# A change to a kernel

A Trainium2 kernel in Tile. Each change is traced through the code before it is run; then its result is given, and at the end why.

## The inputs

From the reference program:

~~~python
D_MODEL = 1024
BATCH = 1
SEQ = 1024
DEPTH = 1
CHUNK = 64
MIX_WIDTH = D_MODEL
RET_WIDTH = MIX_WIDTH // 2
RWKV_WIDTH = MIX_WIDTH - RET_WIDTH
RET_HEADS = 4
RET_HEAD_DIM = RET_WIDTH // RET_HEADS
RWKV_HEAD_DIM = 64
RWKV_HEADS = RWKV_WIDTH // RWKV_HEAD_DIM
DECAY_LORA = 64
AAA_LORA = 64
GATE_LORA = 128
RWKV_COLS = 3 * RWKV_WIDTH + DECAY_LORA + AAA_LORA + GATE_LORA
IN_COLS = 4 * RET_WIDTH + RWKV_COLS
N_GROUPS = 4
EXPERTS_PER_GROUP = 8
N_EXPERTS = N_GROUPS * EXPERTS_PER_GROUP
TOP_K = 2
D_EXPERT = 512
MOE_BLOCK = 128
ROPE_BASE = 10000.0
NORM_EPS = 1e-6
RET_GN_EPS = 1e-5
RWKV_GN_EPS = 64e-5
MLA_HEADS = 8
MLA_Q_LORA = 256
MLA_KV_LORA = 128
MLA_NOPE_DIM = 64
MLA_ROPE_DIM = 32
MLA_V_DIM = 64
ROPE_THETA = 10000.0
Q_BLOCK = 128
SC_DIM = 256
SC_WIDTH = 3
SSD_HEADS = 4
SSD_HEAD_DIM = 64
SSD_GROUPS = 2
SSD_STATE = 128
SSD_CONV_WIDTH = 4
SSD_CHUNK = 128
FFN_DIM = 2816
FFN_CONV_WIDTH = 3
MLA_QK_DIM = MLA_NOPE_DIM + MLA_ROPE_DIM
D_IN = sum(IN_WIDTHS)
def setup_inputs(seed=0):
    out = dict(first_inputs(seed))
    for name, value in second_inputs(seed + 1).items():
        if name != "x":
            out[name + "_2"] = value
    return out
def setup_inputs(seed=0):
    import zlib
    import numpy as np
    out = dict(_drawn_inputs(seed))
    spreads = {}
    factors = {'rwkv_k_k': 2.984,
     'b_route_group': 3.036,
     'norm_mix_post_2': 3.482,
     'norm_ffn_pre_2': 3.415,
     'norm_ffn_post_2': 17.771,
     'mla_q_norm_2': 8.0,
     'mla_kv_norm_2': 8.0,
     'ssd_conv_b_2': 3.513,
     'ssd_d_2': 49.375,
     'ssd_norm_2': 23.698,
     'ffn_conv_b_2': 3.478}
    for name, (base, spread) in spreads.items():
        noise = np.random.default_rng([zlib.crc32(name.encode()), seed]).standard_normal(out[name].shape)
        drawn = base * np.exp(spread * noise) if base else spread * noise
        out[name] = __import__('jax').numpy.asarray(drawn.astype(out[name].dtype))
    for name, factor in factors.items():
        out[name] = (out[name] * factor).astype(out[name].dtype)
    return out
~~~

## The kernel

This version passes the check below. Parts that the changes do not touch are left out, as marked.

~~~python
import math
from contextlib import ExitStack
import numpy as np
import concourse.bacc as bacc
import concourse.bass as bass
import concourse.tile as tile
from concourse import mybir
from concourse.bass_utils import run_bass_kernel_spmd
from concourse.masks import make_identity
F32 = mybir.dt.float32
F32R = mybir.dt.float32r
BF = mybir.dt.bfloat16
# ... lines 13 to 17 left out
P = 128
D = 1024
S = 1024
# ... lines 21 to 23 left out
def rsqrt(K, out, x):
    K.nc.gpsimd.tensor_tensor(out, x, K.mhalf.to_broadcast(list(x.shape)), op=OP.pow)
# ... lines 26 to 32 left out
    def __call__(self, name, bufs=1, space=None):
# ... lines 34 to 58 left out
        self.slots, self.n = [], 0
# ... lines 60 to 62 left out
    def tile(self, shape, dt, name, bufs):
        p, n = self.slots[self.n % bufs]
        self.n += 1
        return p.tile(shape, dt, name=name, bufs=n)
# ... lines 67 to 70 left out
def host1(i):
# ... lines 72 to 81 left out
    up = np.block([[f["rwkv_w_up"][0], pad], [pad, f["rwkv_a_up"][0]]])
    o["lora_up"] = np.ascontiguousarray(up.reshape(P, 2, 4, P).transpose(2, 0, 1, 3)).reshape(4, P, 256)
# ... lines 84 to 115 left out
    o["final_gain"] = f["final_norm_gain"].reshape(1, D)
# ... lines 117 to 119 left out
FD, FB = 2816, 22
QC = {"pre": 0, "qn": 8, "kvn": 10, "sc": 11, "cw": 17, "cb": 41, "sn": 47, "fpre": 49, "fw": 57, "fb": 189}
NQC = 233
def host2(i):
# ... lines 124 to 136 left out
    hd = [np.concatenate([nope[:, :, h], rp[:, :, h], sw[:, :, h]] if h % 2 == 0 else
                         [rp[:, :, h], sw[:, :, h], nope[:, :, h]], axis=-1) for h in range(8)]
    o["w2_q"] = np.ascontiguousarray(np.stack(hd, axis=2).reshape(2, P, 1024).transpose(1, 0, 2)).reshape(P, 2048)
# ... lines 140 to 150 left out
    o["mix_post"], o["ffn_post"] = f["norm_mix_post"], f["norm_ffn_post"]
    o["w2_out"] = f["w_out"][0]
    o["ffn_up"] = np.ascontiguousarray(f["ffn_w_up"][0].reshape(8, P, 2 * FB, P).transpose(2, 1, 0, 3)).reshape(2 * FB, P, 1024)
    o["ffn_down"] = f["ffn_w_down"][0]
    return o
HD, C = 64, 64
NB, NJ = 2, 2
# ... lines 158 to 162 left out
def row_scale(K, pool, sums, n, eps, name, engine=None):
    m = pool.tile(list(sums.shape), F32, name=name + "_m")
    (engine or K.nc.vector).tensor_scalar(m, sums, 1.0 / n, eps, op0=OP.mult, op1=OP.add)
    r = pool.tile(list(sums.shape), F32, name=name + "_r")
    rsqrt(K, r, m)
    return r
def split_in(nc, pool, raw, bufs, name="w"):
    hi = pool.tile(list(raw.shape), F32R, name=name + "hi", bufs=bufs)
# ... lines 171 to 174 left out
def split_w(nc, pool, raw, bufs, name="w"):
    hi = pool.tile(list(raw.shape), F32R, name=name + "hi", bufs=bufs)
    lo = pool.tile(list(raw.shape), F32R, name=name + "lo", bufs=bufs)
# ... lines 178 to 180 left out
def row_sums(nc, pool, rows, name="ss", junk="junk", bufs=1):
    ss = pool.tile([P, len(rows)], F32, name=name)
    for i, x in enumerate(rows):
        nc.scalar.activation(pool.tile([P, D], F32, name=junk, bufs=bufs), x, AF.Square, accum_out=ss[:, i:i + 1])
    return ss
def normed_T(nc, tc, K, load, gains, xhi, xlo, pool, ps, G=2, between=lambda q: None, scales=None, xbufs=4,
             names=("junk", "xn"), behind=None):
    V = nc.vector
    scales = scales or (lambda rows: row_scale(K, pool, row_sums(nc, pool, rows, junk=names[0], bufs=xbufs if names[0] == names[1] else 1), D, EPS, "nr"))
    for q in range(NT // G):
        with ExitStack() as ctx:
            if q and behind:
                ctx.enter_context(tc.issue_after(behind[-1].ins))
            rows = load(range(G * q, G * q + G))
        r = scales(rows)
        xn = []
        for i in range(G):
            y = pool.tile([P, D], F32, name=names[1], bufs=xbufs)
# ... lines 199 to 204 left out
        s = slice(q * G * P, (q + 1) * G * P)
# ... lines 206 to 216 left out
def scaled_T(nc, K, tiles, xhi, xlo, pool, ps, then=lambda t: None):
    for t, (x, r) in enumerate(tiles):
        s = slice(t * P, (t + 1) * P)
        dg = pool.tile([P, P], F32, name="diag")
        nc.vector.tensor_scalar(dg, K.ident, r, None, op0=OP.mult)
# ... lines 222 to 236 left out
    def tile(self, shape, dt, name):
        self.n += 1
        t = self.bank[:, self.n % 2, 0:math.prod(shape[1:])]
        ax = "abc"[:len(shape) - 1]
        return t.rearrange("p (%s) -> p %s" % (" ".join(ax), " ".join(ax)), **dict(zip(ax, shape[1:])))
def mixers1(tc, K, a, mixd, after):
    nc = tc.nc
    V, A, G = nc.vector, nc.scalar, nc.gpsimd
# ... lines 245 to 268 left out
    with tc.tile_pool(name="m1n", bufs=2) as np_, tc.tile_pool(name="m1p", bufs=2, space=PSUM) as ps:
        def load(t):
            x = np_.tile([P, D], F32, name="x", bufs=8)
            nc.sync.dma_start(x, a["x"][t * P:(t + 1) * P])
            return x
        normed_T(nc, tc, K, lambda ts: [load(t) for t in ts], pc[:, 0:8], xhi, xlo, np_, ps, between=lambda q: ws.ahead(2))
# ... lines 275 to 308 left out
    G.affine_select(eye16, eye16, pattern=[[1, 16], [-1, 16]], compare_op=OP.is_equal, fill=0.0, base=0,
                    channel_multiplier=0)
    rkvd = K.dr.tile([14, P, S], F32, name="rkvd")
    vd = K.dr.tile([4, P, 2 * S], F32, name="vd")
    lasts = cp.tile([P, 14], F32, name="lasts")
    def rows_of(b, hf):
        hi, lo = split_w(nc, ww, ws.get(), 4)
        s = slice(hf * 512, (hf + 1) * 512)
# ... lines 317 to 350 left out
    def retention(h):
# ... lines 352 to 358 left out
        for t in range(NT):
# ... lines 360 to 364 left out
            ts_ = slice(t * P, (t + 1) * P)
            p = pj.tile([P, 512], F32, name="pj")
            for k in range(8):
                hi, lo = w[k // 2]
                cs = slice((k % 2) * 512, (k % 2 + 1) * 512)
# ... lines 370 to 433 left out
    def factors(g, q, lup):
        T5 = lambda name, bufs=1: tp.tile([P, NB, T], F32, name=name, bufs=bufs)
        ts_ = slice(q * T, (q + 1) * T)
# ... lines 437 to 462 left out
        for b in range(NB):
            hp = NB * g + b
            A.activation(L[:, b], p[:, 0, b], AF.Tanh, scale=0.5, bias=dc[:, 14 + hp:15 + hp])
            A.activation(tha[:, b], p[:, 1, b], AF.Tanh, scale=0.5, bias=dc[:, 18 + hp:19 + hp])
# ... lines 467 to 489 left out
        for b in range(NB):
            hp = NB * g + b
            A.activation(kp[:, b], tha[:, b], AF.Identity, scale=dc[:, 26 + hp:27 + hp], bias=dc[:, 22 + hp:23 + hp])
            V.scalar_tensor_tensor(kk[:, b], k[:, b], col("kk", hp), p[:, b], op0=OP.mult, op1=OP.mult)
        G.tensor_tensor(kp, kp, k, op=OP.mult)
# ... lines 495 to 500 left out
        for c in range(NC):
            for h in range(2):
                nc.tensor.matmul(p[hs[h], c:c + 1], c4(r)[hs[h], c], K.ones_col[hs[h]], start=True, stop=True)
        bon = lp.tile([P, NC], F32, name="bon")
        V.tensor_copy(bon, p)
        V.scalar_tensor_tensor(kk, tha, 1.0, kk, op0=OP.add, op1=OP.mult)
        BK = tp.tile([P, NC, 2, C], F32, name="BK")
        for h in range(2):
            V.scalar_tensor_tensor(BK[hs[h], :, h, :], c4(kk)[hs[h]], 0.5, c4(L)[hs[h]], op0=OP.mult, op1=OP.mult)
            G.tensor_tensor(BK[hs[h], :, 1 - h, :], c4(kp)[hs[h]], c4(L)[hs[h]], op=OP.mult)
# ... lines 511 to 514 left out
        for c in range(NC):
            for h in range(2):
                nc.tensor.matmul(ps2[h][:, c, :], BK[hs[h], c], AR[hs[h], c], start=True, stop=True)
# ... lines 518 to 521 left out
        for c in range(NC):
            for h in range(2):
                o = hs[1 - h]
                nc.tensor.matmul(p[hs[h], c, :], GR[o, c, h, 0, :], UV[o, c, h, :], start=True, stop=True)
# ... lines 526 to 533 left out
    Q = [slice(32 * q, 32 * q + 32) for q in range(4)]
    hs = [slice(64 * h, 64 * h + 64) for h in range(2)]
# ... lines 536 to 599 left out
    def chain(f, XT, S0):
# ... lines 601 to 612 left out
        for j in range(NJ):
            zs = gv[:, j]
            if not none or j:
# ... lines 616 to 618 left out
                for b in range(NB):
                    for h in range(2):
                        nc.tensor.matmul(z[hs[h], b], f["AR"][hs[h], b * NJ + j, 0, :], St[j][hs[h], b, :],
# ... lines 622 to 624 left out
            for b in range(NB):
                for h in range(2):
                    nc.tensor.matmul(u[hs[h], b], XT[hs[h], b * NJ + j, :], gv[hs[h], j, b], start=True, stop=True)
            V.tensor_copy(UV[hs[0], j, :, 0], u[hs[0]])
            A.activation(UV[hs[1], j, :, 1], u[hs[1]], AF.Copy)
            s = pch.tile([P, NB, C], F32, name="ch")
            for b in range(NB):
                for h in range(2):
                    c = b * NJ + j
                    nc.tensor.matmul(s[hs[h], b], f["BKt"][:, c, 64 * h:64 * h + 64], f["UV"][:, c, h, :],
# ... lines 635 to 642 left out
    def post(g, q, f, lup, St):
        ts_ = slice(q * T, (q + 1) * T)
# ... lines 645 to 647 left out
        for c in range(NC):
            b, j = divmod(c, NJ)
            for h in range(2):
                nc.tensor.matmul(yp[hs[h], c, :], f["AR"][hs[h], c, 1, :], St[j][hs[h], b, :], start=(c == 0), stop=False,
                                 skip_group_check=True)
        for c in range(NC):
            for h in range(2):
                nc.tensor.matmul(yp[hs[h], c, :], f["GR"][:, c, h, 1, :], f["UV"][:, c, h, :], start=False, stop=(c == NC - 1),
                                 skip_group_check=True)
        m = lp.tile([P, NC], F32, name="ym")
        V.tensor_reduce(m, yp, axis=AX.X, op=OP.add)
# ... lines 659 to 664 left out
        V.tensor_reduce(vr, sq, axis=AX.X, op=OP.add)
# ... lines 666 to 671 left out
        G.tensor_tensor(y, y, sq, op=OP.add)
        gp = pi.tile([P, NB, 2, C], F32, name="pi")
        for b in range(NB):
            for h in range(2):
                for j in range(NJ):
                    nc.tensor.matmul(gp[hs[j], b, h], lup[:, b, 256 + 64 * h:320 + 64 * h], sg[:, j * C:(j + 1) * C],
                                     start=True, stop=True)
        gt = tp.tile([P, NB, 2, C], F32, name="ysq")
        A.activation(gt, gp, AF.Copy)
# ... lines 681 to 686 left out
        for j in range(NJ):
            t0 = q * T + j * C
            nc.sync.dma_start(mixd[b:b + NB, :, t0:t0 + C].rearrange("b (h d) t -> d b h t", h=2), gt[hs[j]])
    NQ, NG = S // T, 4 // NB
# ... lines 691 to 704 left out
    def stage1(s):
        g, q = divmod(s, NQ)
        if q == 0:
            lup = lp.tile([P, NB, 384], F32, name="lup", bufs=2)
            for b in range(NB):
                hp = NB * g + b
                nc.sync.dma_start(lup[:, b, 0:256], a["lora_up"][hp])
                nc.sync.dma_start(lup[:, b, 256:384], a["g_up"][:, hp * 128:(hp + 1) * 128])
# ... lines 713 to 722 left out
        with tc.high_priority(offset=PRI):
# ... lines 724 to 744 left out
class Out1:
    def __init__(self, tc, K, a, mixd):
        self.tc, self.K, self.a, self.mixd = tc, K, a, mixd
        self.s_h, self.s_w = Scope(tc, "right"), Scope(tc, "right")
        self.n = 0
    def begin(self):
        nc, a = self.tc.nc, self.a
        self.h = [self.s_h("h%d" % t).tile([P, D], F32, name="h") for t in range(NT)]
        wp = self.s_w("o1w")
        self.whi = wp.tile([P, 8, D], F32R, name="whi")
        self.wlo = wp.tile([P, 8, D], F32R, name="wlo")
# ... lines 756 to 762 left out
    def product(self, t, pp, name):
# ... lines 764 to 767 left out
        load = nc.sync.dma_start(m, self.mixd[:, :, t * P:(t + 1) * P].rearrange("c p t -> p c t"))
        if t >= NT - 3:
            with self.tc.issue_after(load.ins):
# ... lines 771 to 774 left out
        for c in range(2):
            cs = slice(c * 512, (c + 1) * 512)
# ... lines 777 to 786 left out
    def rest(self, xnd, xd, lg, wst):
        tc, nc, K, a = self.tc, self.tc.nc, self.K, self.a
        V, A, G = nc.vector, nc.scalar, nc.gpsimd
        self.wst = wst
        with ExitStack() as ctx:
# ... lines 792 to 800 left out
            g2 = cp.tile([P, D], F32, name="g2")
            nc.sync.dma_start(g2, a["norm2"].to_broadcast([P, D]))
# ... lines 803 to 806 left out
            br = cp.tile([P, 36], F32, name="br")
            nc.sync.dma_start(br, a["b_route"].to_broadcast([P, 36]))
            V.tensor_tensor(wr, wr, g2c[:, :, None].to_broadcast([P, 8, 36]), op=OP.mult)
            def route(t):
# ... lines 811 to 822 left out
                xn = rp.tile([P, D], F32, name="xn")
                A.activation(xn, h, AF.Square, accum_out=ss)
                r = row_scale(K, rp, ss, D, EPS, "n2")
# ... lines 826 to 830 left out
            todo = list(range(NT))
# ... lines 832 to 839 left out
            self.s_h.close()
            return more_weights(tc, wst, self.stored.ins)
NE, NG, EPG, DE = 32, 4, 8, 512
MPRI = 200
SLOTS = 96
# ... lines 845 to 868 left out
def moe(tc, K, a, xn, lg, w12, yd, wst, s_m, then):
# ... lines 870 to 875 left out
    V = nc.vector
# ... lines 877 to 883 left out
        V.tensor_reduce(mx, src, axis=AX.X, op=OP.max)
# ... lines 885 to 888 left out
        V.tensor_reduce(m, e, axis=AX.X, op=OP.max)
# ... lines 890 to 892 left out
    ge, gs, gp = tl([NT, NG], "ge"), tl([NT], "gs"), tl([NT], "gp")
# ... lines 894 to 908 left out
    C = tl([NT, NE], "C", BF)
# ... lines 910 to 945 left out
        V.tensor_scalar(f, pt, 0.0, 8192.0, op0=OP.is_equal, op1=OP.mult)
        V.scalar_tensor_tensor(out_s, pt, -1.0, f, op0=OP.add, op1=OP.add)
        V.tensor_scalar(out_g, out_s, 1, None, op0=OP.logical_shift_right)
# ... lines 949 to 954 left out
    V.tensor_reduce(gs, ge, axis=AX.X, op=OP.add)
    V.reciprocal(gp, gs)
    V.tensor_sub(e2, v2, v1)
    nc.scalar.activation(e2, e2, AF.Exp)
    V.tensor_scalar(wsum, e2, 1.0, None, op0=OP.add)
    V.reciprocal(wsum, wsum)
    V.tensor_mul(w12[:, :, 0], wsum, gp)
    V.tensor_mul(w12[:, :, 1], w12[:, :, 0], e2)
    mx = tl([1], "mxc")
    V.tensor_reduce(mx, cnt, axis=AX.X, op=OP.max)
    over_i = K.keep.tile([P, 1], I32, name="over_i")
    V.tensor_scalar(over_i, mx, float(SLOTS), None, op0=OP.is_gt)
# ... lines 967 to 971 left out
    def expert(xg, idx_g, idx_s, get, nye, last=False):
# ... lines 973 to 1001 left out
        def up():
# ... lines 1003 to 1015 left out
            hd = act.tile([SLOTS, 512], F32, name="hd", bufs=1)
            with tc.high_priority(offset=MPRI):
                nc.scalar.activation(hd, pg, AF.Silu)
                V.tensor_mul(hd, hd, pu)
            st["h"] = hd
        def down():
            p = ps.tile([P, 4, SLOTS], F32, name="mtr")
            for k in range(4):
                nc.tensor.transpose(p[:, k, :], st["h"][:, k::4], K.ident[:SLOTS, :SLOTS])
            hhi, hlo = (act.tile([P, 7, SLOTS], F32R, name="x" + n)[:, 0:4] if last else
                        act.tile([P, 4, SLOTS], F32R, name="h" + n, bufs=1) for n in ("hi", "lo"))
            with tc.high_priority(offset=MPRI):
                nc.scalar.activation(hhi, p, AF.Copy)
                V.tensor_sub(hlo, p, hhi.bitcast(F32))
            py = ps.tile([SLOTS, 1024], F32, name="py", bufs=1)
            for k in range(4):
                hi, lo = split("d", k)
                for c in range(2):
                    mm3(nc, py[:, c * 512:(c + 1) * 512], hhi[:, k, :], hlo[:, k, :],
                        hi[:, c * 512:(c + 1) * 512], lo[:, c * 512:(c + 1) * 512], k == 0, k == 3)
            y = act.tile([SLOTS, D], F32, name="ye", bufs=nye)
            if last:
                V.tensor_copy(y[:, 0:512], py[:, 0:512])
                nc.scalar.activation(y[:, 512:], py[:, 512:], AF.Copy)
            else:
                nc.scalar.activation(y, py, AF.Copy)
            return nc.gpsimd.indirect_dma_start(
                out=yd, out_offset=bass.IndirectOffsetOnAxis(ap=idx_s, axis=0), in_=y, in_offset=None,
                bounds_check=2 * S - 1, oob_is_err=False)
        return gather, xT, up, down
    NX = 2
    xgs = [act.tile([SLOTS, D], F32, name="xg%d" % i, bufs=1) for i in range(NX)]
# ... lines 1048 to 1074 left out
    with tc.If(over > 0):
# ... lines 1076 to 1091 left out
        V.tensor_reduce(nbs, nbf, axis=AX.X, op=OP.add)
        V.tensor_copy(nb, nbs)
        xg = act.tile([SLOTS, D], F32, name="xgo")
# ... lines 1095 to 1122 left out
    V, A = nc.vector, nc.scalar
# ... lines 1124 to 1133 left out
    V.tensor_scalar(n, n, 12582912.0, None, op0=OP.add)
    V.tensor_scalar(n, n, 12582912.0, None, op0=OP.subtract)
# ... lines 1136 to 1157 left out
    V = nc.vector
    e, s, s2, q = (t[:, i] for i in range(4))
    V.scalar_tensor_tensor(e, x, -1.0, x, op0=OP.mult, op1=OP.min)
    nc.scalar.activation(e, e, AF.Exp)
    V.tensor_scalar(s, e, 2.0, None, op0=OP.add)
# ... lines 1163 to 1170 left out
    V.tensor_scalar(e, x, 0.0, None, op0=OP.max)
    V.scalar_tensor_tensor(out, q, 2.0, e, op0=OP.mult, op1=OP.add)
ROWS = 4
def first_loads(tc, a, xd, pc):
# ... lines 1175 to 1186 left out
    fg = p.tile([P, D], F32, name="fg")
    tc.nc.sync.dma_start(fg, a["final_gain"].to_broadcast([P, D]))
    h = [p.tile([P, D], F32, name="h%d" % t) for t in range(ROWS)]
# ... lines 1190 to 1192 left out
def block2(tc, K, a, w12, yd, xd, out, wt, fg, h, s_f):
    nc = tc.nc
    V, A, G = nc.vector, nc.scalar, nc.gpsimd
# ... lines 1196 to 1206 left out
    G.memset(cs[64:128, 1], 1.0)
    yss = qp.tile([P, NT], F32, name="yss")
    xp = s_x("m2x")
    xhi = xp.tile([P, 8, S], F32R, name="xhi")
    xlo = xp.tile([P, 8, S], F32R, name="xlo")
    pj = s_t("m2pj", 4, PSUM)
    up = s_t("m2ut")
    tm0 = up.tile([P, NT, 452], F32, name="tm0")
    ssq = up.tile([P, NT, 2], F32, name="ssq")
    w0 = wt
    ss1 = cp.tile([P, NT], F32, name="ss1")
    with tc.tile_pool(name="m2n", bufs=2) as np_, tc.tile_pool(name="m2np", bufs=2, space=PSUM) as ps:
        def rows(t):
            y = np_.tile([P, 2, D], F32, name="yc", bufs=4)
            src = yd[t * 256:(t + 1) * 256].rearrange("(p k) d -> p k d", k=2)
            for c in ((slice(0, 1), slice(1, 2)) if t == 0 else (slice(0, 2),)):
                nc.sync.dma_start(y[:, c], src[:, c])
            if t < ROWS:
                x = h[t]
            else:
                x = np_.tile([P, D], F32, name="h", bufs=NT - ROWS)
                nc.sync.dma_start(x, xd[t * P:(t + 1) * P])
            for k in range(2):
                V.scalar_tensor_tensor(x, y[:, k], w12[:, t, k:k + 1], x, op0=OP.mult, op1=OP.add)
            junk = lambda: np_.tile([P, D], F32, name="junk", bufs=1)
            A.activation(junk(), x, AF.Square, accum_out=ss1[:, t:t + 1])
            u = y[:, 0]
            (G if t > 1 else V).tensor_tensor(u, x, fg, op=OP.mult)
            ss2 = np_.tile([P, 1], F32, name="ss2")
            A.activation(junk(), u, AF.Square, accum_out=ss2)
            nc.sync.dma_start(xd[t * P:(t + 1) * P], u)
            m = np_.tile([P, 1], F32, name="m12")
            G.tensor_scalar(m, ss1[:, t:t + 1], EPS / D, EPS * EPS, op0=OP.mult, op1=OP.add)
            G.tensor_scalar(ss2, ss2, 1.0 / D, None, op0=OP.mult)
            G.tensor_tensor(m, m, ss2, op=OP.add)
            r = np_.tile([P, 1], F32, name="r12")
            rsqrt(K, r, m)
            return u, r
        def by_token(t):
            ts_ = slice(t * P, (t + 1) * P)
            p = pj.tile([P, 452], F32, name="pj")
            for k in range(8):
                mm3(nc, p, xhi[:, k, ts_], xlo[:, k, ts_], *w0[k], k == 0, k == 7)
            A.activation(tm0[:, t], p, AF.Copy)
            junk = up.tile([P, 384], F32, name="junk")
            A.activation(junk[:, 0:256], tm0[:, t, 0:256], AF.Square, accum_out=ssq[:, t, 0:1])
            A.activation(junk[:, 256:384], tm0[:, t, 256:384], AF.Square, accum_out=ssq[:, t, 1:2])
        scaled_T(nc, K, (rows(t) for t in range(NT)), xhi, xlo, np_, ps, by_token)
    r1 = row_scale(K, cp, ss1, D, EPS, "fn")
    s_f.close()
    s_v = Scope(tc, "right")
    y_cs = s_v("m2v").tile([P, 4, S], F32, name="y_cs")
    y_cv, y_sd = y_cs[:, 0:2], y_cs[:, 2:4]
    ty = s_v("m2y").tile([P, 4 * S], F32, name="tm_y")
    tm = ty[:, 0:NT * 452].rearrange("p (t c) -> p t c", c=452)
    y_at = ty.rearrange("p (k s) -> p k s", k=4)
    s_s = Scope(tc, "right")
    zz = y_sd
    sp = s_s("m2s")
    s_w = Scope(tc, "right")
    wraw = s_w("m2wr")
    ws = Stream(wraw, [([P, 1024], lambda t, b=b: nc.sync.dma_start(t, a["w2_cm"][b])) for b in range(14)], 2, "wc")
    wspl = Ring(wraw, 1)
    ws.ahead(2)
    xbc = [sp.tile([P, S], F32, name="xbc%d" % i) for i in range(6)]
    V.tensor_scalar(ssq[:, :, 0], ssq[:, :, 0], 0.5, None, op0=OP.mult)
    rl = row_scale(K, up, ssq, 128, EPS, "rl")
    V.tensor_copy(tm[:, :, 384:452], tm0[:, :, 384:452])
    for t in range(NT):
        V.tensor_scalar(tm[:, t, 0:256], tm0[:, t, 0:256], rl[:, t, 0:1], None, op0=OP.mult)
        V.tensor_scalar(tm[:, t, 256:384], tm0[:, t, 256:384], rl[:, t, 1:2], None, op0=OP.mult)
    s_t.close()
# ... lines 1279 to 1303 stand in the diff
        hi, lo = wspl.tiles([([P, 1024], "wchi"), ([P, 1024], "wclo")], F32R, 2)
        A.activation(hi, w, AF.Copy)
        V.tensor_sub(lo, w, hi.bitcast(F32))
        for hf in range(2):
            p = pj.tile([P, 512], F32, name="pj")
            for k in range(8):
                mm3(nc, p, hi[:, k * P:(k + 1) * P], lo[:, k * P:(k + 1) * P],
                    xhi[:, k, hf * 512:(hf + 1) * 512], xlo[:, k, hf * 512:(hf + 1) * 512], k == 0, k == 7)
            yield p
    ones = sp.tile([P, P], F32, name="ones")
    V.memset(ones, 1.0)
    tri = sp.tile([P, P], F32, name="tri")
    G.affine_select(tri, ones, pattern=[[1, P]], compare_op=OP.is_ge, fill=0.0, base=0, channel_multiplier=-1)
    aft = sp.tile([P, P], F32, name="aft")
    G.affine_select(aft, ones, pattern=[[-1, P]], compare_op=OP.is_gt, fill=0.0, base=0, channel_multiplier=1)
    dt = sp.tile([P, NT, 4], F32, name="dt")
    adt = sp.tile([P, NT, 4], F32, name="adt")
    ae = sp.tile([P, 4], F32, name="ae")
    dec = sp.tile([P, 3, NT, 4], F32, name="dec")
    def decays(ps):
        V.tensor_tensor(adt, tm[:, :, 448:452], srow[:, 0:1, :].to_broadcast([P, NT, 4]), op=OP.add)
        softplus(nc, xbc[4][:, 0:16 * NT].rearrange("p (i t h) -> p i t h", i=4, t=NT), dt, adt)
        A.activation(ae, srow[:, 1, :], AF.Exp)
        V.scalar_tensor_tensor(adt, dt, -1.0, ae[:, None, :].to_broadcast([P, NT, 4]), op0=OP.mult, op1=OP.mult)
        p = ps.tile([P, 512], F32, name="tr")[:, 0:12 * NT].rearrange("p (i c) -> p i c", i=3)
        for i, m in enumerate((tri, aft, ones)):
            nc.tensor.matmul(p[:, i, :], m, adt.rearrange("p t h -> p (t h)"), start=True, stop=True)
        A.activation(dec.rearrange("p i t h -> p i (t h)"), p, AF.Exp)
    def padded():
        u = up.tile([P, S + 4], F32, name="cu")
        G.memset(u[:, 0:4], 0.0)
        return u
    for j in range(6):
        u = padded()
        for hf, p in enumerate(block()):
            A.activation(u[:, 4 + hf * 512:4 + (hf + 1) * 512], p, AF.Copy)
        b = (j + 2) % 6
        tap = lambda i: half[:, 6 * i + b:6 * i + b + 1]
        y = up.tile([P, S], F32, name="cy")
        A.activation(y, u[:, 4:], AF.Identity, scale=tap(3), bias=half[:, 24 + b:25 + b])
        for i in (2, 1, 0):
            V.scalar_tensor_tensor(y, u[:, 1 + i:1 + i + S], tap(i), y, op0=OP.mult, op1=OP.add)
        th = up.tile([P, S], F32, name="cth", bufs=1)
        A.activation(th, y, AF.Tanh)
        V.scalar_tensor_tensor(xbc[j], th, 1.0, y, op0=OP.add, op1=OP.mult)
        if j == 1:
            with tc.tile_pool(name="m2rt", bufs=1) as rt, tc.tile_pool(name="m2rp", bufs=2, space=PSUM) as ps:
                rope_table(nc, K, a, rt, ps, cs[:, 0], cs[:, 1], xbc[5])
                decays(ps)
    def others():
        for j in range(2):
            for hf, p in enumerate(block()):
                A.activation(zz[:, j, hf * 512:(hf + 1) * 512], p, AF.Copy)
                yield
        for j in range(2):
            tap = lambda i: pc[:, QC["sc"] + 2 * i + j:QC["sc"] + 2 * i + j + 1]
            c = up.tile([P, S], F32, name="cth", bufs=1)
            for hf, p in enumerate(block()):
                A.activation(c[:, hf * 512:(hf + 1) * 512], p, AF.Copy)
                yield
            u = padded()
            for hf, p in enumerate(block()):
                V.tensor_mul(u[:, 4 + hf * 512:4 + (hf + 1) * 512], p, c[:, hf * 512:(hf + 1) * 512])
                yield
            y = up.tile([P, S], F32, name="cy")
            A.activation(y, u[:, 4:], AF.Copy, scale=tap(2))
            for i in (1, 0):
                V.scalar_tensor_tensor(y, u[:, 2 + i:2 + i + S], tap(i), y, op0=OP.mult, op1=OP.add)
            for hf, p in enumerate(block()):
                s = slice(hf * 512, (hf + 1) * 512)
                V.tensor_mul(y_cv[:, j, s], p, y[:, s])
                yield
    s_d = Scope(tc)
# ... lines 1377 to 1383 left out
    def ssd(c):
        s = slice(c * P, (c + 1) * P)
# ... lines 1386 to 1412 left out
        py = pu.tile([P, 2, 256], F32, name="pu")
# ... lines 1414 to 1443 left out
        V.scalar_tensor_tensor(zt, zt, 1.0, zr, op0=OP.add, op1=OP.mult)
# ... lines 1445 to 1462 left out
    s_h, s_l, s_k, s_t = Scope(tc, "right"), Scope(tc, "right"), Scope(tc), Scope(tc)
    kp = s_k("m2k")
    vt = kp.tile([P, NT, 512], F32, name="vt")
    kq = [s_h("m2h").tile([P, 8, S], F32R, name="kq0"), kp.tile([P, 8, S], F32R, name="kq1")]
# ... lines 1467 to 1487 left out
    def latents(i):
        c = (0, 128, 256, 320)[i]
        for q in range(2):
# ... lines 1491 to 1493 left out
            s = slice(q * 512, (q + 1) * 512)
# ... lines 1495 to 1500 left out
    def rope_keys(hf):
        s = slice(hf * 512, (hf + 1) * 512)
        p = pu.tile([P, 512], F32, name="pu")
        nc.tensor.matmul(p, sel[64:128], krT[64:128, s], start=True, stop=True)
        for x, r in enumerate((slice(64, 128), slice(0, 64))):
# ... lines 1506 to 1508 left out
    def rope_copy(hf):
        s = slice(hf * 512, (hf + 1) * 512)
        for x, r in enumerate((slice(64, 128), slice(0, 64))):
            G.tensor_copy(kq[1][r, 2 * x:2 * x + 2, s], kq[0][r, 2 * x:2 * x + 2, s])
    def up_k(i, hf, pu):
        s = slice(hf * 512, (hf + 1) * 512)
        p = pu.tile([P, 512], F32, name="pu")
        c = slice(i * 128, (i + 1) * 128)
        mm3(nc, p, wk[0][:, c], wk[1][:, c], lhi[2][:, s], llo[2][:, s], True, True)
        for x, r in enumerate((slice(0, 64), slice(64, 128))):
# ... lines 1519 to 1521 left out
    def up_v(t):
        s = slice(t * P, (t + 1) * P)
# ... lines 1524 to 1526 left out
    def queries(hd, hf, pu):
        c = slice(hd * 128, (hd + 1) * 128)
        s = slice(hf * 512, (hf + 1) * 512)
# ... lines 1530 to 1533 left out
        V.tensor_mul(q, p, cs[:, hd % 2, s])
        hi, lo = (kq[hd // 2 % 2][:, 4 + 2 * (hd % 2) + j, s] for j in range(2))
# ... lines 1536 to 1557 left out
    V.tensor_scalar(ysr, ysr, 0.5, None, op0=OP.mult)
# ... lines 1559 to 1566 left out
    G.affine_select(neg, neg, pattern=[[-1, P]], compare_op=OP.is_ge, fill=-1.0e30, base=0, channel_multiplier=1)
# ... lines 1568 to 1575 left out
    def scores(qb, hd):
        n = (qb + 1) * P
        kh, kl, qh, ql = (kq[hd // 2 % 2][:, 2 * (hd % 2) + j] for j in (0, 1, 4, 5))
        qs = slice(qb * P, n)
# ... lines 1580 to 1591 left out
        live[qb, hd] = pr
    def values(n, qb, i):
        hds = (2 * i, 2 * i + 1)
        prs = [live.pop((qb, hd)) for hd in hds]
        o = pO[:, n % 4]
        for c in range(0, qb + 1, 4):
# ... lines 1598 to 1609 left out
            for j in range(m):
                k = c + j
                for x, hd in enumerate(hds):
                    nc.tensor.matmul(o[64 * x:64 * x + 64], vt[:, k, hd * 64:(hd + 1) * 64], ts[x][:, j], start=(k == 0), stop=(k == qb))
# ... lines 1614 to 1617 left out
    def out_weights(k):
        for c in range(2):
            raw = rw.tile([P, 512], F32, name="wo")
            s = slice(c * 512, (c + 1) * 512)
# ... lines 1622 to 1626 left out
    for hd in range(2):
        scores(0, hd)
    for n, (qb, i) in enumerate(jobs):
# ... lines 1630 to 1641 left out
        if wo is None and i > 1 and not work:
            s_l.close()
            s_w, s_r = Scope(tc, "right"), Scope(tc, "right")
            w4 = s_w("m2wo").tile([P, 8, S], F32R, name="wo")
            rw = s_r("m2wr", 4)
# ... lines 1647 to 1653 left out
    s_r.close()
# ... lines 1655 to 1660 left out
    order = [0, 1, FB, FB + 1] + [b + FB * i for b in range(2, FB) for i in range(2)]
    up = [([P, 1024], lambda t, b=b: nc.sync.dma_start(t, a["ffn_up"][b])) for b in order]
    ws = Stream(wraw, up, 4, "wf")
# ... lines 1664 to 1667 left out
    gpost = rp.tile([P, D], F32, name="gpost", bufs=1)
    nc.sync.dma_start(gpost, a["mix_post"].to_broadcast([P, D]))
    def post(parts, gain, x, pool):
        m = pool.tile([P, D], F32, name="mix", bufs=1)
        ss = pool.tile([P, 2], F32, name="mss")
        for c, p in enumerate(parts):
            s = slice(c * 512, (c + 1) * 512)
# ... lines 1675 to 1677 left out
        r = row_scale(K, pool, ss[:, 0:1], D, EPS, "mr")
        V.scalar_tensor_tensor(x, m, r, x, op0=OP.mult, op1=OP.add)
        return m
    def mixed(t):
        s = slice(t * P, (t + 1) * P)
        x2 = rp.tile([P, D], F32, name="x2")
# ... lines 1684 to 1690 left out
            V.tensor_sub(lo, y[:, :, s], hi.bitcast(F32))
            ys.append((hi, lo))
        parts = []
        for c in range(2):
            cs_ = slice(c * 512, (c + 1) * 512)
            p = po.tile([P, 512], F32, name="po")
            for k in range(8):
                hi, lo = ys[k // 4]
                last[0] = mm3(nc, p, hi[:, k % 4], lo[:, k % 4], wo[k][0][:, cs_], wo[k][1][:, cs_], k == 0, k == 7)
            parts.append(p)
        m = post(parts, gpost, x2, rp)
        G.dma_start(xd[s], x2)
        ss = rp.tile([P, 1], F32, name="xss")
        A.activation(m, x2, AF.Square, accum_out=ss)
        return x2, row_scale(K, rp, ss, D, EPS, "xr")
    raw = {"t1": y_at[:, :, 0:512], "t4": y_cs[:, :, 0:512], "x22": y_at[:, :, 512:], "t3": y_cs[:, :, 512:]}
    pre = pc[:, QC["fpre"]:QC["fpre"] + 8]
    def weights(b):
        def parts(x):
            hi, lo = wp.tiles([([P, 512], "wfhi"), ([P, 512], "wflo")], F32R, len(wp.slots))
            A.activation(hi, x, AF.Copy)
            V.tensor_sub(lo, x, hi.bitcast(F32))
            return hi, lo
        w = ws.take(1)[0]
        a11, a12 = w[:, 0:512], w[:, 512:1024]
        yield parts(a11)
        yield parts(a12)
        w = ws.take(1)[0]
        a21, a22 = w[:, 0:512], w[:, 512:1024]
        s1, s2, s3, s4 = (up.tile([P, 512], F32, name="ws%d" % i) for i in range(1, 5))
        V.tensor_add(s1, a21, a22)
        V.tensor_sub(s2, s1, a11)
        yield parts(s2)
        V.tensor_sub(s3, a11, a21)
        yield parts(s3)
        yield parts(s1)
        V.tensor_sub(s4, a12, s2)
        yield parts(s4)
        yield parts(a22)
    class Pair:
        def __init__(self, b):
            self.b, self.w = b, weights(b)
            self.a = pj.tile([P, 512], F32, name="pa")
        def product(self, p, x, first):
            hi, lo = next(self.w)
            xh, xl = X[x]
            for k in range(4):
                s = slice(k * P, (k + 1) * P)
                for i, (l, r) in enumerate(((hi[:, s], xl), (lo[:, s], xh), (hi[:, s], xh))):
                    nc.tensor.matmul(p, l, r[:, k], start=first and k == 0 and i == 0, stop=k == 3 and i == 2, skip_group_check=True)
        def kept(self, n):
            s = up.tile([P, 512], F32, name=n)
            A.activation(s, self.a, AF.Copy)
            return s
        def one_two(self):
            self.product(self.a, "x11", True)
            self.e = pj.tile([P, 512], F32, name="pe")
            self.product(self.e, "x21", True)
        def one(self):
            self.product(self.a, "x11", True)
            self.s1 = self.kept("s1")
        def two(self):
            self.e = pj.tile([P, 512], F32, name="pe")
            self.product(self.e, "x21", True)
        def sum_one_two(self):
            self.c = [up.tile([P, S], F32, name="c%d" % i) for i in range(2)]
            V.tensor_add(self.c[0][:, 0:512], self.e, self.s1)
        def six(self):
            self.product(self.a, "t2", False)
            self.s2 = self.kept("s2")
        def seven(self):
            self.d = pd.tile([P, 512], F32, name="pd")
# ... lines 1763 to 1769 stand in the diff
            A.activation(self.c[0][:, 512:], self.a, AF.Copy)
            g = self.conv(0)
            A.activation(g, g, AF.Silu)
            self.product(self.d, "t4", False)
            V.tensor_add(self.c[1][:, 0:512], self.d, self.s2)
            y = self.conv(1)
            V.tensor_mul(y, g, y)
            G.dma_start(hd[self.b], y)
        def conv(self, i):
            b, c = self.b + FB * i, self.c[i]
            tap = lambda i: pc[:, QC["fw"] + 44 * i + b:QC["fw"] + 44 * i + b + 1]
            y = up.tile([P, S], F32, name="y%d" % i)
            A.activation(y, c, AF.Identity, scale=tap(2), bias=pc[:, QC["fb"] + b:QC["fb"] + b + 1])
            for n in (1, 2):
                V.scalar_tensor_tensor(y[:, n:], c[:, 0:S - n], tap(2 - n), y[:, n:], op0=OP.mult, op1=OP.add)
            return y
    pairs, last = [], [None]
    def early(b):
        pairs.append(Pair(b))
        pairs[b].one_two()
    def split_x(n, x, s):
        hi, lo = (y[:, :, s] for y in X[n])
        A.activation(hi, x, AF.Copy)
        V.tensor_sub(lo, x, hi.bitcast(F32))
    for t in range(NT):
        x, r = mixed(t)
        if t == NT - 1:
            with tc.issue_after(last[0].ins):
                early(0)
        dg = rp.tile([P, P], F32, name="diag")
        V.tensor_scalar(dg, K.ident, r, None, op0=OP.mult)
        s = slice(t % 4 * P, (t % 4 + 1) * P)
        new = []
        for q in range(2):
            p = pn.tile([P, 4, P], F32, name="tr")
            for j in range(4):
                k = 4 * q + j
                nc.tensor.matmul(p[:, j], x[:, k * P:(k + 1) * P], dg, start=True, stop=True)
            y = raw[("t1", "t4")[q] if t < 4 else "x22"][:, :, s] if t < 4 or q else rp.tile([P, 4, P], F32, name="xq0", bufs=1)
            V.tensor_tensor(y, p, pre[:, 4 * q:4 * q + 4, None].to_broadcast([P, 4, P]), op=OP.mult)
            if t < 4:
                split_x(("x11", "x21")[q], y, s)
            elif not q:
                V.tensor_sub(raw["t1"][:, :, s], y, raw["t1"][:, :, s])
            new.append(y)
        if t >= 4:
            x12, x22 = new
            t1, t3, t4 = (raw[n][:, :, s] for n in ("t1", "t3", "t4"))
            t2 = rp.tile([P, 4, P], F32, name="xq1", bufs=1)
            V.tensor_sub(t2, x22, t1)
            split_x("t2", t2, s)
            V.tensor_sub(t3, x22, x12)
            V.tensor_sub(t4, t4, t2)
    with tc.issue_after(last[0].ins):
        early(1)
    s_p.close()
    s_w.close()
    s_h.close()
    s_t = Scope(tc)
    tp = s_t("ft")
    X.update({n: [tp.tile([P, 4, 512], F32R, name=n + s) for s in ("hi", "lo")] for n in ("t3", "t1", "x22", "t4")})
    up = s_t("fu")
    pd = s_c("fpj1", 2, PSUM)
    px = s_c("fpj2", 2, PSUM)
    hd = [K.dr.tile([P, S], F32, name="hdn%d" % b) for b in range(FB)]
    def split_sum(n):
        for k in range(0, 4, 2):
            hi, lo = (y[:, k:k + 2] for y in X[n])
            A.activation(hi, raw[n][:, k:k + 2], AF.Copy)
            V.tensor_sub(lo, raw[n][:, k:k + 2], hi.bitcast(F32))
    for p in pairs:
        p.s1 = p.kept("s1")
        if not p.b:
            p.sum_one_two()
    pairs[0].six()
    split_sum("t3")
    pairs[0].seven()
    split_sum("t1")
    pairs[0].five()
    split_sum("x22")
# ... lines 1850 to 1862 stand in the diff
    bs = Stream(bring, [([P, 512], f) for f in bl], 4, "br")
# ... lines 1864 to 1869 stand in the diff
        hh, hl, wh, wl = wdp.tiles([([P, 512], n) for n in ("hh", "hl", "wdhi", "wdlo")], F32R, KL + 1)
        for y, hi, lo in ((x, hh, hl), (w, wh, wl)):
            A.activation(hi, y, AF.Copy)
            V.tensor_sub(lo, y, hi.bitcast(F32))
        return (hh, hl), (wh, wl)
    for b in range(FB):
        if b > 1:
            pairs[b].two()
        if b:
            pairs[b].sum_one_two()
            pairs[b].six()
            pairs[b].seven()
            pairs[b].five()
        if b == FB - 1:
            part0 = both(hs.take(1)[0], bs.take(1)[0])
        if 1 < b + 1 < FB:
            pairs.append(Pair(b + 1))
# ... lines 1887 to 1892 stand in the diff
    s_r.close()
    s_t.close()
    s_u.close()
    s_x.close()
    wdp.add(s_c("fdw1", KL), KL)
    hring.add(s_c("fhr1"), 6)
    bring.add(s_c("fbr1"), 2)
    dp, rp = s_c("fds"), s_c("fdo")
# ... lines 1901 to 1907 stand in the diff
        return st.take(n)
    def down(bank, first, value, then=None):
        def block(k):
            x = value(k)
            return part0 if k == 0 and value is plain1 else both(x, load(bs)[0])
        def products(k, i, h, w):
            s = slice(i * P, (i + 1) * P)
            for n, (l, r) in enumerate(((h[0], w[1]), (h[1], w[0]), (h[0], w[0]))):
                nc.tensor.matmul(bank[i], l[:, s], r, start=first and k == 0 and n == 0, stop=k == HB - 1 and n == 2, skip_group_check=True)
        n = HB - KL if then else HB
        for k in range(n):
            h, w = block(k)
            for i in range(4):
                products(k, i, h, w)
        last = [block(k) for k in range(n, HB)]
        for i in range(4) if then else ():
            for k, (h, w) in zip(range(n, HB), last):
# ... lines 1925 to 1942 stand in the diff
        V.tensor_sub(x, x, S2[k])
        return x
    def rows(t):
        x = rp.tile([P, D], F32, name="fx", bufs=5)
        nc.sync.dma_start(x, xd[t * P:(t + 1) * P])
        return x, [None, None], rp.tile([P, 2], F32, name="mss", bufs=5)
    def half_row(st, c, p, room=None):
        x, m, ss = st
        m[c] = p if room is None else room
        A.activation(rp.tile([P, 512], F32, name="mjunk", bufs=2), p, AF.Square, accum_out=ss[:, c:c + 1])
        V.tensor_mul(m[c], p, gp[:, c * 512:(c + 1) * 512])
    def finish(t, st):
        x, m, ss = st
        with tc.high_priority(offset=20):
            V.tensor_add(ss[:, 0:1], ss[:, 0:1], ss[:, 1:2])
            r = row_scale(K, rp, ss[:, 0:1], D, EPS, "mr")
        for c in range(2):
# ... lines 1960 to 1974 stand in the diff
    down(bankA, False, lambda k: S1[k])
    for i in range(4):
        A.activation(o22[:, i], bankA[i], AF.Copy)
        V.tensor_add(o22[:, i], o22[:, i], bankB[i])
    down(bankB, False, lambda k: load(hs)[0])
    for i in range(4):
        V.tensor_add(o21[:, i], o21[:, i], bankB[i])
    for i in range(4):
        st = rows(4 + i)
        half_row(st, 0, o21[:, i])
        half_row(st, 1, o22[:, i])
        finish(4 + i, st)
    sts = [rows(i) for i in range(4)]
    for i, st in enumerate(sts):
        half_row(st, 0, o11[:, i])
    def end(i):
        with tc.high_priority(offset=20):
            half_row(sts[i], 1, bankA[i], rp.tile([P, 512], F32, name="mix", bufs=2))
        finish(i, sts[i])
    down(bankA, False, rest, end)
    s_h.close()
    s_c.close()
class Consts:
    pass
def build(nc, a, out):
    with tile.TileContext(nc, schedule_with_timeline_sim=True) as tc, tc.tile_pool(name="cst", bufs=1) as cst, \
            tc.tile_pool(name="dr", bufs=1, space=bass.MemoryType.DRAM) as dr:
        K = Consts()
        K.cst, K.nc = cst, nc
        K.mhalf = cst.tile([P, 1], F32, name="mhalf")
        nc.gpsimd.memset(K.mhalf, -0.5)
        K.log_g = log_g()
        K.ident = cst.tile([P, P], F32, name="ident")
        make_identity(nc, K.ident)
        K.pc2 = cst.tile([P, NQC], F32, name="pc2")
        nc.sync.dma_start(K.pc2, a["pc2"])
        K.ones_col = cst.tile([P, 1], F32, name="ones_col")
        nc.vector.memset(K.ones_col, 1.0)
        K.ones_bf = cst.tile([P, P], BF, name="ones_bf")
        nc.vector.memset(K.ones_bf, 1.0)
        K.before_bf = cst.tile([P, P], BF, name="before_bf")
        nc.gpsimd.affine_select(K.before_bf, K.ones_bf, pattern=[[1, P]], compare_op=OP.is_gt, fill=0.0, base=0,
                                channel_multiplier=-1)
        K.blk256 = cst.tile([P, NT], F32, name="blk256")
        nc.gpsimd.iota(K.blk256, pattern=[[256, NT]], base=0, channel_multiplier=0,
                       allow_small_or_imprecise_dtypes=True)
        xnd = dr.tile([S, D], F32, name="xnd")
        yd = dr.tile([2 * S, D], F32, name="yd")
        xd = dr.tile([S, D], F32, name="xd")
        K.dr = dr
        mixd = dr.tile([8, P, S], F32, name="mixd")
        s_k = Scope(tc)
        w12 = cst.tile([P, NT, 2], F32, name="w12")
        o1 = Out1(tc, K, a, mixd)
        mixers1(tc, K, a, mixd, o1.early)
        K.keep = s_k("keep")
        lg = K.keep.tile([P, NT, 36], F32, name="lgt")
        s_e = Scope(tc)
        wst = expert_weights(nc, a, s_e("mearly"))
        s_m = o1.rest(xnd, xd, lg, wst)
        first = []
        moe(tc, K, a, xnd, lg, w12, yd, wst, s_m, lambda: first.append(first_loads(tc, a, xd, K.pc2)))
        s_e.close()
        s_k.close()
        block2(tc, K, a, w12, yd, xd, out, *first[0])
def kernel(**inputs):
    arrays = host1(inputs)
    arrays.update(host2(inputs))
    nc = bacc.Bacc("TRN2", target_bir_lowering=False, num_devices=1)
    a = {n: nc.dram_tensor(n, v.shape, mybir.dt.from_np(v.dtype), kind="ExternalInput").ap() for n, v in arrays.items()}
    out = nc.dram_tensor("out", (S, D), F32, kind="ExternalOutput").ap()
    build(nc, a, out)
    res = run_bass_kernel_spmd(nc, [arrays], core_ids=[0]).results[0]
    return np.asarray(res["out"]).reshape(1, S, D)
~~~

## The check

Each version is built for the chip and then run in the instruction-level simulator with its race detector on. The run must end, and the outputs must be finite and agree with the reference within bounds. A version can fail by a data race, a semaphore race, a deadlock, NaN or inf, wrong values, a read of memory that it has not written, or a refusal by the build. The simulator fills memory that was never written with NaN and refuses most reads of bytes that still belong to an earlier tile. Tile gives a tile its slot at its first write; tiles of one tag take their slots in the order in which the code first writes them, while other ready work may be reordered; a deadlock over slots is found when the kernel is built. The race detector takes semaphore waits and drains, with what follows from them, as order. Queue order serves between TensorE's matmuls and transposes, except in the row-tile case below; on another engine it does not order a compute instruction's write after an earlier compute instruction's read, whatever the distance. It also counts as data races, when nothing orders them, two engines on one PSUM bank and 32-partition quadrant, reads included; two matmuls from different row tiles of one tiling mode into one bank and quadrant; and two Pool instructions in which different Q7 cores both read or both write the same 16 partitions, the cores being counted from each operand's start partition. A wait on an engine's compute instruction covers its earlier compute instructions. Most reads of SBUF or PSUM bytes last written under another tensor's name are refused, padding included.

## Change 1, to the kernel above

~~~diff
--- before.py
+++ after.py
@@ -1279,25 +1279,7 @@
     wspl.add(s_w("m2ws"), 1)
     up = s_x("m2u", 2)
     pj = s_x("m2pk", 3, PSUM)
-    HB = FB // 2
-    td = [K.dr.tile([P, 4, 512], F32, name="td%d" % k) for k in range(HB)]
-    wd = a["ffn_down"].rearrange("(k p) (c n) -> k p c n", p=P, c=2)
-    def weight_sums(u):
-        k, s = u // 2, slice(u % 2 * 256, (u % 2 + 1) * 256)
-        t = up.tile([P, 4, 256], F32, name="tq", bufs=1)
-        for r in range(2):
-            nc.sync.dma_start(t[:, 2 * r:2 * r + 2], wd[k + HB * r][:, :, s])
-        b11, b12, b21, b22 = (t[:, i] for i in range(4))
-        V.tensor_sub(b11, b12, b11)
-        V.tensor_sub(b12, b22, b12)
-        V.tensor_sub(b22, b22, b11)
-        V.tensor_sub(b21, b21, b22)
-        nc.gpsimd.dma_start(td[k][:, :, s], t)
-    units = list(range(2 * HB))
     def block():
-        for u in units[:2]:
-            weight_sums(u)
-        del units[:2]
         w = ws.get()
         wk = w.rearrange("p (k c) -> p k c", k=8)
         G.tensor_tensor(wk, wk, pc[:, 0:8, None].to_broadcast([P, 8, P]), op=OP.mult)
@@ -1763,7 +1745,7 @@
             self.product(self.d, "t3", True)
         def five(self):
             self.product(self.a, "t1", False)
-            s4 = self.kept("s4")
+            s4 = self.kept("s1")
             V.tensor_add(self.c[1][:, 512:], self.d, s4)
         def three_four(self):
             self.product(self.a, "x22", False)
@@ -1850,13 +1832,28 @@
     split_sum("t4")
     s_v.close()
     s_h = Scope(tc, "right")
+    hp = s_h("fh")
+    HB = FB // 2
+    td = [K.dr.tile([P, 4, 512], F32, name="td%d" % k) for k in range(HB)]
+    wd = a["ffn_down"].rearrange("(k p) (c n) -> k p c n", p=P, c=2)
+    def weight_sums(u):
+        k, s = u // 2, slice(u % 2 * 256, (u % 2 + 1) * 256)
+        t = tqp.tile([P, 4, 256], F32, name="tq")
+        for r in range(2):
+            nc.sync.dma_start(t[:, 2 * r:2 * r + 2], wd[k + HB * r][:, :, s])
+        b11, b12, b21, b22 = (t[:, i] for i in range(4))
+        V.tensor_sub(b11, b12, b11)
+        V.tensor_sub(b12, b22, b12)
+        V.tensor_sub(b22, b22, b11)
+        V.tensor_sub(b21, b21, b22)
+        nc.gpsimd.dma_start(td[k][:, :, s], t)
     T1, T3, T4, T2 = range(4)
     H = lambda k, r: lambda t: nc.sync.dma_start(t, hd[k][:, r * 512:(r + 1) * 512])
     W = lambda k, c: lambda t: nc.sync.dma_start(t, wd[k][:, c])
     T = lambda k, i: lambda t: nc.sync.dma_start(t, td[k][:, i])
     ks = range(HB)
-    hl = [H(0, 0)] + [H(k, 0) for k in ks] + [H(k + HB, r) for k in ks for r in range(2)]
-    hl += [H(k + HB, 1) for k in ks] * 2 + [H(k + HB, 0) for k in ks]
+    hl = [H(k, 0) for k in ks] + [H(*x) for k in ks for x in ((k + HB, 0), (k, 0))]
+    hl += [H(k + HB, 1) for k in ks] * 3 + [H(k + HB, 0) for k in ks]
     bl = [W(k, 0) for k in ks] + [W(k + HB, 0) for k in ks] + [T(k, i) for i in (T2, T3, T1, T4) for k in ks] + [W(k + HB, 1) for k in ks]
     hring, bring, wdp = Ring(s_h("fhr"), 2), Ring(s_h("fbr"), 2), Ring(s_h("fdw"), 1)
     hs = Stream(hring, [([P, 512], f) for f in hl], 8, "hr")
@@ -1864,6 +1861,7 @@
     wraw.add(s_h("fwr1"), 1)
     ws.ahead(4)
     s_r = Scope(tc, "right")
+    tqp = s_r("ftq", 2)
     wp.add(s_r("fw1"), FW2)
     KL = 4
     def both(x, w):
@@ -1887,6 +1885,7 @@
             pairs[b + 1].one()
         pairs[b].three_four()
         ws.ahead(5 if b == 0 else 2 * b + 6)
+        weight_sums(b)
         if b == HB + 1:
             hs.ahead(2)
             bs.ahead(2)
@@ -1901,7 +1900,7 @@
     S1, S2, S3 = ([dp.tile([P, 512], F32, name="s%d_%d" % (i, k)) for k in range(HB)] for i in (1, 2, 3))
     o11, o21, o22 = (dp.tile([P, 4, 512], F32, name=n) for n in ("o11", "o21", "o22"))
     gp = dp.tile([P, D], F32, name="fgp")
-    nc.sync.dma_start(gp, a["ffn_post"].to_broadcast([P, D]))
+    nc.gpsimd.dma_start(gp, a["ffn_post"].to_broadcast([P, D]))
     bankA, bankB = ([q.tile([P, 512], F32, name=n) for q, n in z for _ in range(2)] for z in (((px, "px"), (pj, "pe")), ((pj, "pa"), (pd, "pd"))))
     def load(st, n=1):
         st.ahead(st.n + st.depth)
@@ -1925,18 +1924,17 @@
                 products(k, i, h, w)
             then(i)
     def plain1(k):
-        if k < HB - 2:
-            H(k + 2, 1)(S1[k + 2])
-        a11 = load(hs)[0]
+        G.dma_start(S1[k], hd[k][:, 512:])
+        return load(hs)[0] if k else None
+    def plain2(k):
+        a12, a11 = load(hs, 2)
         V.tensor_sub(S3[k], a11, S1[k])
-        return a11
-    def plain2(k):
-        a12, a22 = load(hs, 2)
-        V.tensor_sub(S2[k], a22, S3[k])
         return a12
+    def second(k):
+        V.tensor_sub(S2[k], load(hs)[0], S3[k])
+        return S2[k]
     def diff(k):
-        a22 = load(hs)[0]
-        V.tensor_add(S1[k], S1[k], a22)
+        V.tensor_add(S1[k], S1[k], load(hs)[0])
         return S3[k]
     def rest(k):
         x = load(hs)[0]
@@ -1960,15 +1958,13 @@
             s = slice(c * 512, (c + 1) * 512)
             V.scalar_tensor_tensor(x[:, s], m[c], r, x[:, s], op0=OP.mult, op1=OP.add)
             nc.sync.dma_start(out[t * P:(t + 1) * P, s], x[:, s])
-    for k in range(2):
-        H(k, 1)(S1[k])
     down(bankA, True, plain1)
     for i in range(4):
         A.activation(o11[:, i], bankA[i], AF.Copy)
     down(bankB, True, plain2)
     for i in range(4):
         V.tensor_add(o11[:, i], o11[:, i], bankB[i])
-    down(bankA, False, lambda k: S2[k])
+    down(bankA, False, second)
     for i in range(4):
         A.activation(o21[:, i], bankA[i], AF.Copy)
     down(bankB, True, diff)
~~~

### Trace

1. The hunks, in order.
 - Hunk 1 removes `weight_sums`, `td`, `wd`, `HB` and `units` from before `block()`, along with the two units issued per `block()`. Tag `tq` leaves pool `m2u`.
 - Hunk 2 changes `five`: `kept("s4")` becomes `kept("s1")` in pool `fu`.
 - Hunk 3 re-creates `td`, `wd`, `HB` and `weight_sums` after `s_v.close()`, adds an empty pool `fh`, and lengthens and reorders the load list `hl`.
 - Hunk 4 adds pool `ftq` with 2 buffers.
 - Hunk 5 calls `weight_sums(b)` once per trip of the pair loop.
 - Hunk 6 moves the `gp` load to the Pool queue.
 - Hunks 7 and 8 rewrite `plain1`, `plain2` and `diff`, add `second`, and drop the two `H(k, 1)(S1[k])` preloads.

2. Hunk 1 and hunk 5, counts. `units` had 2*HB = 22 entries. The loop `for b in range(FB)` now makes 22 calls, b = 0..21. Unit 0 gives k=0, columns 0:256; unit 1 gives k=0, columns 256:512; unit 21 gives k=10, columns 256:512. Every `td[k]` is fully written. The first reader is `T(k, i)`, entry 22 or later of `bl`. With b = 12 issuing two `bs` entries and the rest coming after the loop, the reads follow the writes in program order, and Tile tracks `td` as a tile. This closes.

3. `weight_sums` values. `t[:, 2 * r:2 * r + 2]` gets wd[k + 11r], columns c = 0,1, so b11, b12, b21, b22 are as before. The four subtractions are unchanged. `tqp` is bound before the loop calls the function. This closes.

4. Hunk 3, the stream order. New `hl`: 11 of H(k,0), then 11 pairs H(k+11,0), H(k,0), then 33 of H(k+11,1), then 11 of H(k+11,0), 77 in all. The consumers are:
 - `part0` takes H(0,0); `plain1` takes one load for each k = 1..10, so 11.
 - `plain2` takes two per k: a12 = H(k+11,0), a11 = H(k,0), so 22.
 - `second`, `diff` and the later `load(hs)[0]` lambda take 11 each, so 33.
 - `rest` takes 11.
 The total is 77, and each entry matches its reader.

5. Are the sums the same? S1 = a21 is loaded in `plain1`; S3 = a11 - S1 is formed in `plain2`, before `diff` adds a22 to S1. S2 = a22 - S3 is formed in `second`, which runs before `rest` reads it. For k=0, `plain1(0)` returns None, but `block` returns `part0` for k == 0 without touching x. `value is plain1` holds because `plain1` itself is passed. The values agree with the old code.

6. Can the `hr` ring jam? `load` issues up to entry n+7 of an 8-slot ring, into the slot of entry n-1. Entry n-1 was split by `both`, subtracted or added in an earlier trip, and those instructions are already traced. With `load(hs, 2)` the entries n-2 and n-1 are likewise finished. No cycle there.

7. Hunk 6: a plain broadcast DMA of the same dtype from the Pool queue involves no cast, and the tile `gp` is new. Legal.

8. Space for hunk 4: `tq` is 4*256*4 = 4096 bytes, 8 KiB with two buffers, while dropping `s4` frees 2048 bytes. `FW2` and the widths of some neighbouring pools are in left-out lines, so the total cannot be formed.

9. Hunk 2. Which slots does tag `s1` have? `kept` does `s = up.tile([P, 512], F32, name=n)`, and `up` is `s_t("fu")`. `Scope.__call__(self, name, bufs=1, space=None)` gives one buffer. So `s1`, `c0`, `c1`, `y0` and `y1` each have a single slot. Tags must follow `name`: were they to follow the variable `s`, the old `six` (`s2`) would already share with pair 1's `s1`.

10. Steady trip, b = 5: `one` of pair 5 wrote `s1` in trip 4. `sum_one_two` reads it, then `five` writes the new `s1` and `V.tensor_add(self.c[1][:, 512:], self.d, s4)` reads it. Only then does `pairs[6].one()` write `s1`. Each tile is finished before the next is first written. The steady state closes. Last trip, b = 21: no next pair, so it closes too.

11. First trips. Before the loop, `for p in pairs:` covers pairs 0 and 1, both made by `early`. The order is:
 - `pairs[0].kept("s1")`: tile s1#1, read by `pairs[0].sum_one_two()`.
 - `pairs[1].kept("s1")`: tile s1#2. The `if not p.b` skips its sum.
 - `pairs[0].six()` uses `s2`, then `seven()`.
 - `pairs[0].five()` now writes s1#3.
 The only reader of s1#2 is `pairs[1].sum_one_two()`, traced in trip b = 1, after `pairs[0].three_four()` of trip 0.

12. Could the scheduler run that reader early, freeing the slot? It is `V.tensor_add(self.c[0][:, 0:512], self.e, self.s1)`, the first write of pair 1's `c0`. Tag `c0` has one slot, held by pair 0's `c0`. That tile is written by `A.activation(self.c[0][:, 512:], self.a, AF.Copy)` in pair 0's `three_four` and read by `self.conv(0)` after it. So pair 1's sum waits for pair 0's `three_four`.

13. Does pair 0's `three_four` wait for s1#3? It begins with `self.product(self.a, "x22", False)`, matmuls that overwrite the sum in bank `self.a`. The copy in `five` reads `self.a` with only x11, t2 and t1 in it, so the matmuls must follow that copy. The copy is the first write of s1#3. The circle is complete: s1#3 waits for release of s1#2, which waits for pair 1's add, which waits for pair 0's `c0`, which waits for `three_four`, which waits for the x22 product, which waits for the copy into s1#3. In the earlier code the copy went to `s4`, a slot of its own, and no such edge existed.

14. Weighing. The load reordering, the moved sums and the values hold. The circle in step 13 uses printed lines only and exists for every schedule, since tiles of one tag are first written in code order. The space growth is only a possibility. The forecast is that the build finds a deadlock over the slots of `s1` and `c0` in pool `fu`.

Verdict before the run: it deadlocks (chance of passing: 4 in 100).

### Result

The version deadlocked.

~~~text
DeadlockException: Deadlock detected!
Tile c0_21893 (needed by I-21895, InstTensorTensor from kernel.py::1739) is waiting for a slot of tag 'c0' (without tag= or offset=, a tile's tag is its name) of pool 'fu' (bufs=1); all of that tag's slots are held by c0_21719.
Tile wf_22026 (needed by I-22027, InstDMACopy from kernel.py::1644) is waiting for a slot of tag 'wf' (without tag= or offset=, a tile's tag is its name) of pool 'fwr1' (bufs=1); all of that tag's slots are held by wf_21829.
Tile s1_21790 (needed by I-21791, InstActivation from kernel.py::1725) is waiting for a slot of tag 's1' (without tag= or offset=, a tile's tag is its name) of pool 'fu' (bufs=1); all of that tag's slots are held by s1_21722.
Tile wf_22182 (needed by I-22183, InstDMACopy from kernel.py::1644) is waiting for a slot of tag 'wf' (without tag= or offset=, a tile's tag is its name) of pool 'fwr' (bufs=3); all of that tag's slots are held by wf_21883, wf_22022, wf_22024.
Tile s2_21918 (needed by I-21919, InstActivation from kernel.py::1725) is waiting for a slot of tag 's2' (without tag= or offset=, a tile's tag is its name) of pool 'fu' (bufs=1); all of that tag's slots are held by s2_21746.
Tile wfhi_21999 (needed by I-22001, InstActivation from kernel.py::1693) is waiting for a slot of tag 'wfhi' (without tag= or offset=, a tile's tag is its name) of pool 'fw' (bufs=4); all of that tag's slots are held by wfhi_21838, wfhi_21860, wfhi_21958, wfhi_21977.
Tile br_25309 (needed by I-25310, InstDMACopy from kernel.py::1852) is waiting for a slot of tag 'br' (without tag= or offset=, a tile's tag is its name) of pool 'fbr' (bufs=2); all of that tag's slots are held by br_23780, br_25284.
Tile pa_21957 (needed by I-21962, InstMatmult from kernel.py::1722) is waiting for a slot of tag 'pa' (without tag= or offset=, a tile's tag is its name) of pool 'fpj' (bufs=2); all of that tag's slots are held by pa_21580, pa_21636.
[cut]
~~~

## Trying a fix

Steps 11 to 13 found this fault. Tile s1_21790 is the copy in `five` of pair 0, held off by pair 1's s1_21722. That tile's reader is the add needing c0_21893, held off by pair 0's c0_21719. The other printed waits are consistent with queueing behind this circle; the message is cut.

~~~diff
--- before.py
+++ after.py
@@ -1746,5 +1746,5 @@
         def five(self):
             self.product(self.a, "t1", False)
-            s4 = self.kept("s1")
+            s4 = self.kept("y0")
             V.tensor_add(self.c[1][:, 512:], self.d, s4)
         def three_four(self):
~~~

The copy in `five` now borrows the single slot of `y0`. Its earlier holder ends at the previous pair's `V.tensor_mul(y, g, y)`, and the copy's only reader is traced before `conv(0)` takes the slot, so the wait points backward only. The tile's 2048 bytes fit the 4096-byte slot and pool `fu` does not grow. `conv(0)` writes its whole tile before reading it. What remains is the space for `ftq`, or a fault in the reordered loads that the deadlock hid. Chance of passing: 83 in 100.

The patched version passed the check.

The run confirms that the circle is gone and that the build finds room for `ftq`; the patched version was not run on a chip. The patch cures the fault. It adds a wait that the `s4` version did not have: the copy in `five` now also waits for the previous pair's `V.tensor_mul(y, g, y)`. Taking `s4` back would also remove the circle, for 2048 bytes in `fu`; no run tried whether they fit beside `ftq`. No run tested the load or `gp` hunks alone.

## Why change 1 failed

The deciding rule comes from the check's text and the message: tiles of one tag take its slots in the order of their first writes in the code, and a name in pool `fu` has one slot. Before the change the same prologue loop was safe, because the copy in `five` had the tag `s4` to itself and did not need the slot in which pair 1's first sum was still waiting.

On a chip. The build stops while the instructions are being ordered, so no program exists and nothing reaches a chip.

The trace in hindsight. The forecast was right, and by the true cause: steps 11 to 13 decided it.

Step 13 has one false phrase: "matmuls that overwrite the sum". `product` with `first` False gives `start=False`, so they add to it; the edge to the earlier copy is the same.

The recounts agree: 22 units, 77 entries of `hl`, 4096 bytes per `tq` tile. Step 6 rested on left-out lines of `Stream` and step 8 on left-out widths. The patched version keeps both parts, so those two doubts are settled for the build and the simulator.

To carry over. When a change merges two tags of a pool, list every tile of the merged tag in code order, the prologue before the loop included. Check that each tile's last use can come before the first write of the tile that needs its slot, which with one slot is the next tile, and follow any other slot that this use must wait for.
